# A change to a kernel

A Trainium2 kernel in raw Bass. Each change is traced through the code before it is run; then its result is given, and at the end why.

## The inputs

From the reference program:

~~~python
D_MODEL = 1024
BATCH = 1
SEQ = 512
DEPTH = 2
MEM_LEN = 256
N_EVEN = (DEPTH + 1) // 2
N_ODD = DEPTH // 2
MIX_WIDTH = D_MODEL
EPS = 1e-6
Q_BLOCK = 128
HGRN_DIM = 128
HGRN_WIDTH = MIX_WIDTH // 2
HGRN_HEADS = HGRN_WIDTH // HGRN_DIM
HGRN_CHUNK = 64
DIFF_WIDTH = MIX_WIDTH - HGRN_WIDTH
DIFF_HEADS = 4
DIFF_V_DIM = DIFF_WIDTH // DIFF_HEADS
DIFF_QK_DIM = DIFF_V_DIM // 2
FOX_WIDTH = MIX_WIDTH // 2
FOX_HEADS = 8
FOX_DIM = FOX_WIDTH // FOX_HEADS
CONV_CH = MIX_WIDTH - FOX_WIDTH
CONV_WIDTH = 31
XATTN_HEADS = 4
XATTN_DIM = D_MODEL // XATTN_HEADS
D_FF = 2816
EVEN_IN = 4 * HGRN_WIDTH + 3 * DIFF_WIDTH
EVEN_SPLITS = [HGRN_WIDTH, 2 * HGRN_WIDTH, 3 * HGRN_WIDTH, 4 * HGRN_WIDTH,
               4 * HGRN_WIDTH + DIFF_WIDTH, 4 * HGRN_WIDTH + 2 * DIFF_WIDTH]
ODD_IN = 3 * FOX_WIDTH + FOX_HEADS + 2 * CONV_CH
ODD_SPLITS = [FOX_WIDTH, 2 * FOX_WIDTH, 3 * FOX_WIDTH, 3 * FOX_WIDTH + FOX_HEADS,
              3 * FOX_WIDTH + FOX_HEADS + CONV_CH]
~~~

The reference program's inputs, by name, type and shape:

~~~text
x: float32 [1, 512, 1024]
mem: float32 [1, 256, 1024]
ffn_norm_pre: float32 [2, 2, 1024]
ffn_norm_post: float32 [2, 2, 1024]
ffn_w_gate: float32 [2, 2, 1024, 2816]
ffn_w_up: float32 [2, 2, 1024, 2816]
ffn_w_down: float32 [2, 2, 2816, 1024]
mix_norm_pre: float32 [2, 1024]
mix_norm_post: float32 [2, 1024]
even_w_in: float32 [1, 1024, 3584]
even_w_out: float32 [1, 1024, 1024]
hgrn_lb_logits: float32 [1, 512]
hgrn_norm_g: float32 [1, 512]
diff_lambda: float32 [1, 4, 64]
diff_norm_g: float32 [1, 512]
odd_w_in: float32 [1, 1024, 2568]
odd_w_out: float32 [1, 1024, 1024]
fox_f_bias: float32 [1, 8]
conv_w: float32 [1, 31, 512]
conv_b: float32 [1, 512]
conv_ln_g: float32 [1, 512]
conv_ln_b: float32 [1, 512]
xattn_norm_pre: float32 [2, 1024]
xattn_norm_post: float32 [2, 1024]
mem_norm_g: float32 [2, 1024]
xattn_w_q: float32 [2, 1024, 1024]
xattn_w_kv: float32 [2, 1024, 2048]
xattn_w_o: float32 [2, 1024, 1024]
~~~

## The kernel

This version passes the check below. Parts that the changes do not touch are left out, as marked.

~~~python
import math
from collections import Counter
import numpy as np
import concourse.bass as bass
from concourse import mybir
D = 1024
SEQ = 512
MEM = 256
FF = 2816
DEPTH = 2
assert (DEPTH + 1) // 2 == 1
P = 128
KT = D // P
# ... lines 14 to 17 left out
GC = 512
PK = 2
RAW_SLOTS = 4
SPLIT_SLOTS = 4
# ... lines 22 to 34 left out
MEM_G, HGRN_G, DIFF_G, CONV_B, LN_G, LN_B, CONV_TAPS = 64, 80, 84, 88, 92, 96, 100
# ... lines 36 to 47 left out
def stages():
    out = []
    def ffn(l, j):
        for n, (_, ng) in enumerate(FF_GROUPS):
            out.append(("gate_up", l, (j, n), ng, KT // PK))
            if n < len(FF_GROUPS) - 1:
                out.append(("quads", l, (j, n), 1, len(quad_pieces())))
            else:
                out.append(("down", l, (j, n), 2, ng))
    for l in range(DEPTH):
        ffn(l, 0)
        out.append(("even_in", l, None, 7, 4) if l % 2 == 0 else ("odd_in", l, None, 6, 4))
        late = l % 2
        out.append(("kv", l, None, KV_GROUPS - late, 2))
        out.append(("mix_out", l, "late_kv" if late else None, 2, 4))
        out.append(("xq", l, None, 2, 4))
        out.append(("xo", l, None, 2, 4))
# ... lines 65 to 73 left out
def build(nc, A, out):
    f32, f32r, bf16, i8 = mybir.dt.float32, mybir.dt.float32r, mybir.dt.bfloat16, mybir.dt.int8
    ALU, ACT, AX = mybir.AluOpType, mybir.ActivationFunctionType, mybir.AxisListType
    MUL, ADD, SUB = ALU.mult, ALU.add, ALU.subtract
# ... lines 78 to 80 left out
    def place(name, shape, dt=f32, at=None, size=FLOAT):
        n = (int(np.prod(shape[1:])) * size + 31) // 32 * 32
        if at is None:
            at = top[0]
            top[0] += n
        assert at + n <= nc.sbuf_usable_end, (name, at + n - nc.sbuf_usable_end)
        return nc.alloc_sbuf_tensor_at(name, shape, dt, offset=at)
# ... lines 88 to 95 left out
    raw = place("raw", [P, RAW_SLOTS, PK, GC])
    whi = place("whi", [P, SPLIT_SLOTS, PK, GC], f32r)
    wlo = place("wlo", [P, SPLIT_SLOTS, PK, GC], f32r)
# ... lines 99 to 106 left out
    ones = place("ones", [P, P])
# ... lines 108 to 111 left out
    result_squares = place("result_squares", [P, TT, 2])
    h_squares = place("h_squares", [P, TT])
    var_in = place("var_in", [P, TT])
    rstd_in = place("rstd_in", [P, TT])
    rstd_in_hi = place("rstd_in_hi", [P, TT], f32r)
    rstd_in_lo = place("rstd_in_lo", [P, TT], f32r)
    ident_r = place("ident_r", [P, P], f32r)
    negmax = place("negmax", [P, 2, 2])
    rowsum = place("rowsum", [P, 2, 2])
    recip = place("recip", [P, 2, 2])
    lam = place("lam", [P, 8])
    tile_decay = place("tile_decay", [P, 4, TT])
    fbias = place("fbias", [FOX_HEADS, 8])
    head_sel = place("head_sel", [FOX_HEADS, FOX_HEADS, P], f32r)
    ident_bf = place("ident_bf", [P, P], bf16, size=2)
    causal_neg = place("causal_neg", [P, P], bf16, size=2)
    level_mask = place("level_mask", [P, len(LEVELS) + 1, P], i8, size=1)
    top[0] = (top[0] + 511) // 512 * 512
    w_at = top[0]
    at = lambda n: w_at + n * FLOAT
# ... lines 132 to 193 left out
    PS = nc.alloc_psum_tensor("ps", [P, 8, 512], f32)
    flat = lambda t: t.rearrange("p a b -> p (a b)")
    paired = lambda t: t.rearrange("p (a b) n -> p a (b n)", b=2)
    blocks_of = lambda b0, b1: PS[:, b0:b1, :].rearrange("p a (b j) -> p (a b) j", j=P)
    def sem(name):
        return nc.alloc_semaphore(name)
    x_loaded = [sem("first_half_loaded"), sem("second_half_loaded")]
    mem_loaded, rows_loaded, rest_loaded, small_loaded, stored = map(sem, (
# ... lines 202 to 207 stand in the diff
        "consts_ready", "tables_ready", "vec_ready", "rest_ready", "mem_squared", "mem_scaled", "memT_ready", "lam_exp"))
    transposed, x_transposed, post_gain_loaded, post_gain_used = map(sem, (
        "transposed", "x_transposed", "post_gain_loaded", "post_gain_used"))
    h_ready, xhi_ready, xlo_ready, m_hi_ready, m_lo_ready = map(sem, (
        "h_ready", "xhi_ready", "xlo_ready", "m_hi_ready", "m_lo_ready"))
    h_squared, ring_squared, ring_summed = map(sem, ("h_squared", "ring_squared", "ring_summed"))
    var_ready, rstd_ready, rstd_in_split, mean_ready, spread_ready, spread_used = map(sem, (
        "var_ready", "rstd_ready", "rstd_in_split", "mean_ready", "spread_ready", "spread_used"))
    gate_scaled, up_scaled, gate_silu, product_ready, sums_ready, mid_hi_ready, mid_lo_ready = map(sem, (
        "gate_scaled", "up_scaled", "gate_silu", "product_ready", "sums_ready", "mid_hi_ready", "mid_lo_ready"))
    w11_loaded, w12_loaded, w21_loaded, combined, product_done, product_read, product_copied = map(sem, (
        "w11_loaded", "w12_loaded", "w21_loaded", "combined", "product_done", "product_read", "product_copied"))
    tile_done, y_ready, y_squared, proj_ready, v_ready, y_mixed = map(sem, (
        "tile_done", "y_ready", "y_squared", "proj_ready", "v_ready", "y_mixed"))
    scores_ready, negmax_ready, exp_done, probs_ready = map(sem, (
        "scores_ready", "negmax_ready", "exp_done", "probs_ready"))
    probsT_ready, probsT_copied, o_ready, o_copied = map(sem, (
        "probsT_ready", "probsT_copied", "o_ready", "o_copied"))
    head_scaled, kv_copied, recip_ready = sem("head_scaled"), sem("kv_copied"), sem("recip_ready")
    half_read = sem("half_read")
    squares_added = sem("squares_added")
    pT_hi_ready, pT_lo_ready, xv_hi_ready, xv_lo_ready = map(sem, (
        "pT_hi_ready", "pT_lo_ready", "xv_hi_ready", "xv_lo_ready"))
    xk_hi_ready, xk_lo_ready, xq_hi_ready, xq_lo_ready = map(sem, (
        "xk_hi_ready", "xk_lo_ready", "xq_hi_ready", "xq_lo_ready"))
    softplus_ready, level_diff, level_exp, level_ready, level_scores, level_merged = map(sem, (
        "softplus_ready", "level_diff", "level_exp", "level_ready", "level_scores", "level_merged"))
    decay_ready, cross_ready, cross_scores, cross_copied, cum_ready, cum_hi_ready, cum_lo_ready = map(sem, (
        "decay_ready", "cross_ready", "cross_scores", "cross_copied", "cum_ready", "cum_hi_ready", "cum_lo_ready"))
    sigmoid_ready, conv_ready, conv_added, conv_summed, conv_centred, conv_scaled = map(sem, (
        "sigmoid_ready", "conv_ready", "conv_added", "conv_summed", "conv_centred", "conv_scaled"))
    y_silu, cv_scaled = sem("y_silu"), sem("cv_scaled")
    input_var_ready, input_rstd_ready, rows_scaled = map(sem, ("input_var_ready", "input_rstd_ready", "rows_scaled"))
    STAGES = stages()
# ... lines 242 to 253 left out
    def straight(kind, ng):
        return A_GROUPS if kind == "even_in" else ng
    def group_pieces(kind, g, n, arg=None):
        return 1 if kind == "odd_in" and ODD_COLS[g][0] == "c_f" else \
            n + 2 if arg == "late_kv" and g == 0 else n
    total_pieces = sum(group_pieces(kind, g, n, arg) for kind, _, arg, ng, n in STAGES for g in range(ng))
# ... lines 260 to 262 left out
        return kind in ("even_in", "odd_in", "xq") or (kind == "gate_up" and arg[1] == 0)
# ... lines 264 to 266 left out
    def ends_sublayer(kind, arg):
        return kind in ("mix_out", "xo", "down")
    def post_gain_rows(kind, l, arg):
        if kind == "down":
            return A["ffn_norm_post"][l, arg[0]:arg[0] + 1]
        return A["mix_norm_post" if kind == "mix_out" else "xattn_norm_post"][l:l + 1]
    def post_scale(kind):
        return 2.0 if kind == "down" else 1.0
    def scaled_rows(kind, l, arg):
        return kind == "gate_up" and (l, arg[0]) != (0, 0)
    def opens_scaled(n_stage):
        return n_stage + 1 < len(STAGES) and STAGES[n_stage + 1][0] == "gate_up"
    def opens(n_stage):
        return n_stage + 1 < len(STAGES)
# ... lines 281 to 284 left out
    raw_of, raw_split, passes = [], [], []
    for kind, _, arg, ng, n in STAGES:
        if kind != "quads":
            for _ in range(sum(group_pieces(kind, g, n, arg) for g in range(ng))):
                raw_of.append(len(raw_split))
                raw_split.append(len(raw_of) - 1)
            continue
        place_of = lambda name, q: len(raw_of) + piece_of(quad_units().index((name, q)))
        passes.append((len(raw_of), len(raw_split), FF_GROUPS[arg[1]][0]))
        raw_split += [place_of("B22", min(q + 1, QUADS - 1)) for q in range(0, QUADS, 2)]
        raw_of += [None] * n
    pass_of = {base: k for k, (base, _, _) in enumerate(passes)}
    units_at = {base + i: (k, units) for k, (base, _, _) in enumerate(passes) for i, units in enumerate(quad_pieces())}
# ... lines 298 to 302 left out
    def product_out(k, name):
        pairs = sum(opening(i) for i in range(k))
# ... lines 305 to 316 left out
    def sum_made(k, name, q):
        return len(SUMS) * k + 1 + SUMS.index(name if name == "T1" else name + (" late" if q == QUADS - 1 else " early"))
    def loaded_corners(k):
        return 16 * QUADS * (k + 1)
    def mid_number(l, j, g):
        return N_FF * (2 * l + j) + g
    def unit_source(k, name, q):
        first_raw = passes[k][1]
# ... lines 325 to 330 stand in the diff
            for i in range(group_pieces(kind, g, n, arg)):
                gated = kind == "gate_up" or from_h(kind, arg)
                first = gain_of(kind, l, arg) if gated else None
                wide = column_name(kind, g) == "c_f"
                piece_gain.append(None if not gated else [first + k for k in range(KT)] if wide else
                                  [first + PK * i + k for k in range(PK)])
    assert len(piece_gain) == total_pieces
    def piece_rows(t, slot, n):
        return t[:, slot].rearrange("p a (b n) -> p (a b) n", n=PK * GC // n)
    class Engine:
# ... lines 341 to 356 left out
        def group_done(self):
            self.eng.wait_ge(pieces_used, self.piece + SPLIT_SLOTS)
# ... lines 359 to 365 left out
    def _(sp):
# ... lines 367 to 381 left out
        def load(n, halves):
            slot = n % RAW_SLOTS
            if n >= RAW_SLOTS:
                sp.wait_ge(lo_made, raw_split[n - RAW_SLOTS] + 1 + RAW_SLOTS)
            for dst, src in halves(slot):
                sp.dma_start(dst, src).then_inc(raw_full[slot], 16)
        def load_corners(k, l, j, corners=range(3)):
            base, _, q0 = passes[k]
# ... lines 390 to 392 left out
            else:
                sp.wait_ge(lo_made, passes[k - 1][0] + len(quad_pieces()) + RAW_SLOTS)
                if q0 == 0:
                    sp.wait_ge(pieces_used, base - 4 * FF_GROUPS[0][1] + 1 + SPLIT_SLOTS)
# ... lines 397 to 401 left out
        def last_corner(w, k0, n):
            def halves(slot):
                for i in range(n):
                    yield raw[:, slot, i, :], w[k0 + 2 * i * P:k0 + (2 * i + 1) * P, GC:D]
            def columns_of(slot):
                for i in range(2):
                    c = slice(i * 256, (i + 1) * 256)
                    yield raw[:, slot, 0, c], w[k0:k0 + P, GC + i * 256:GC + (i + 1) * 256]
            return halves if n == 2 else columns_of
        def two_rows(w, k0, c0):
            def halves(slot):
                for i in range(2):
                    yield raw[:, slot, i, :], w[(k0 + i) * P:(k0 + i + 1) * P, c0:c0 + GC]
            return halves
        def gate_and_up(l, j, kp, c0):
            def halves(slot):
                for i, name in enumerate(("ffn_w_gate", "ffn_w_up")):
                    w = A[name][l, j].rearrange("(k p) n -> p k n", p=P)
                    yield raw[:, slot, :, i * 256:(i + 1) * 256], w[:, 2 * kp:2 * kp + 2, bass.ds(c0, 256)]
            return halves
        def four_rows(w, k0, c0):
            def halves(slot):
                dst = raw[:, slot].rearrange("p a (b n) -> p (a b) n", n=256)
# ... lines 425 to 428 left out
        def forget_rows(w, c0):
            def halves(slot):
                dst = raw[:, slot].rearrange("p a (b n) -> p (a b) n", n=P)
# ... lines 432 to 436 left out
        for kind, l, arg, ng, np_ in STAGES:
            first_piece = piece
            if kind == "gate_up":
                j, n = arg
                g0 = FF_GROUPS[n][0]
                for g in range(ng):
                    for kp in range(4):
# ... lines 444 to 447 left out
                        if loads == RAW_SLOTS:
# ... lines 449 to 451 left out
                        if piece and piece + 4 * ng in pass_of and g == (2 if n == 0 else 1) and kp < 3:
                            load_corners(pass_of[piece + 4 * ng], l, j, (kp,))
                    if g == ng - 1 and not piece:
                        load_corners(0, l, j)
                piece += 4 * ng
                continue
            if kind == "quads":
# ... lines 459 to 463 left out
                piece += np_
                continue
            for g in range(ng):
                for n_piece in range(group_pieces(kind, g, np_, arg)):
# ... lines 468 to 471 left out
                    elif kind == "down":
                        j, n = arg
                        src = two_rows(A["ffn_w_down"][l, j], 2 * FF_GROUPS[n][0] + 2 * kp, g * GC)
                    elif kind == "kv":
                        src = four_rows(A["xattn_w_kv"][l], 4 * kp, g * 256)
                    elif kind == "even_in":
                        src = two_rows(A["even_w_in"][l // 2], 2 * kp, EVEN_COLS[g][1])
                    elif kind == "odd_in":
# ... lines 480 to 489 left out
            if ends_sublayer(kind, arg):
                sp.wait_ge(pieces_used, first_piece + 1 + SPLIT_SLOTS)
# ... lines 492 to 495 left out
        assert piece == total_pieces
# ... lines 497 to 502 left out
    def _(pool):
# ... lines 504 to 510 left out
        E.run(g.memset(ones[:], 1.0))
# ... lines 512 to 549 left out
        for n_stage, (kind, l, arg, ng, np_) in enumerate(STAGES):
            base_piece = E.piece
            E.piece += sum(group_pieces(kind, g_, np_, arg) for g_ in range(ng))
            if from_h(kind, arg) and not scaled_rows(kind, l, arg):
                power(TT, 0, rstd_in, var_in)
            if base_piece == 0:
                power(MT, 8)
            if kind == "even_in":
                make_tables()
                power(16)
                for _ in range(4):
# ... lines 561 to 563 left out
            elif kind == "odd_in":
                E.await_(conv_ready)
                for c in range(1, CONV_T):
                    E.await_(conv_ready)
                    if c > 1:
                        E.own()
                    E.run(g.tensor_tensor(ring[:, 0, :], conv[:, 0, :] if c == 1 else ring[:, 0, :], conv[:, c, :],
                                          ADD), conv_added)
# ... lines 572 to 578 stand in the diff
                input_power(1)
                power(1, 2)
                power(1, 3)
                input_power(2)
                input_power(3)
            elif ends_sublayer(kind, arg):
                for t in range(TT):
                    power(1, t)
    @block.scalar
    def _(act):
        E = Engine(act, scalar_step)
        a = nc.scalar.activation
        def split(n):
            slot = n % SPLIT_SLOTS
            if raw_of[n] is None:
                split_units(n, slot)
                return
            from_slot = raw_of[n] % RAW_SLOTS
# ... lines 597 to 602 stand in the diff
            hi, full = piece_rows(whi, slot, len(gains)), piece_rows(raw, from_slot, len(gains))
            for k, c in enumerate(gains):
                last = a(hi[:, k, :], full[:, k, :], ACT.Copy, scale=vec[:, c:c + 1])
            last.then_inc(hi_made, 1)
        def split_units(n, slot):
            k, units = units_at[n]
            _, first_raw, _ = passes[k]
            for i, (name, q) in enumerate(units):
                if name == "B11":
                    act.wait_ge(w11_loaded, loaded_corners(k))
                elif name == "B21":
                    act.wait_ge(w21_loaded, loaded_corners(k))
                elif name == "B22":
                    at_raw = first_raw + q // 2
                    act.wait_ge(raw_full[at_raw % RAW_SLOTS], 32 * (at_raw // RAW_SLOTS + 1))
# ... lines 618 to 621 left out
                last = a(whi[:, slot, i, :], unit_source(k, name, q), ACT.Copy)
            last.then_inc(hi_made, 1)
        def split_next():
            if E.piece + LOOKAHEAD < total_pieces:
                split(E.piece + LOOKAHEAD)
            E.piece += 1
        def open_hi(t, bank, bs=(0, 1)):
            for b in bs:
                E.await_(x_transposed)
                E.run(a(xhi[:, 4 * b:4 * b + 4, tile(t)], x_unit(bank, t, b), ACT.Copy), xhi_ready)
        def square_h(t, scratch):
            E.run(a(scratch, h[:, t, :], ACT.Square, scale=1.0 / math.sqrt(D), accum_out=h_squares[:, t:t + 1]), h_squared)
        def square_result(kind, bank, t, g):
            src = PS[:, bank + t, :]
            if kind == "down":
# ... lines 637 to 641 left out
            E.run(a(y_scratch[:, n % 2, :], src, ACT.Square, scale=post_scale(kind) / math.sqrt(D),
                    accum_out=result_squares[:, t, g:g + 1]), y_squared)
        def square_tile(kind, bank, t, done):
            if t == TT - 1:
                act.wait_ge(pieces_used, done)
            elif kind != "down":
                E.await_(tile_done)
            square_result(kind, bank, t, 1)
        def close_sublayer(kind, n, n_stage):
            first, second = 4 * (E.group % 2), 4 * ((E.group + 1) % 2)
            done = E.piece + SPLIT_SLOTS
            split_next()
            if kind != "down":
# ... lines 655 to 657 left out
            for _ in range(n - 4):
                split_next()
            E.group += 2
            if kind == "down":
# ... lines 662 to 666 left out
            if not opens(n_stage):
# ... lines 668 to 670 left out
            def scale_rows(t):
                E.await_(input_rstd_ready)
                E.run(a(y_rows[:, t, :], h[:, t, :], ACT.Copy, scale=rstd_in[:, t:t + 1]), rows_scaled)
            if opens_scaled(n_stage):
# ... lines 675 to 719 left out
        def input_hi(k, ready=None):
            if ready is not None:
                E.await_(ready)
            E.run(a(xhi[:, k, :], y[:, k, :], ACT.Copy), xhi_ready)
        softplus_last = [None]
        def softplus_step(n):
# ... lines 726 to 729 left out
            elif n == 1:
                E.run(a(soft[:], soft[:], ACT.Exp, scale=-1.0))
            elif n == 2:
                E.run(a(soft[:], soft[:], ACT.Ln, bias=ones[:, 0:1]), softplus_ready)
            if n < 3:
                softplus_last[0] = E.last
        def memory_input(l, ks=range(KT)):
            for k in ks:
                E.run(a(m_hi[l % 2][:, k, :], memT[:, k, :], ACT.Copy,
                        scale=vec[:, MEM_G + l * KT + k:MEM_G + l * KT + k + 1]), m_hi_ready)
# ... lines 740 to 751 left out
        def normalize_fox(i):
            E.await_(recip_ready)
            nk = (i % TT + 1) * P
            for m in range(2):
                part = fox_probs[0][:, i % 2, m, 0:nk]
                E.run(a(part, part, ACT.Copy, scale=recip[:, i % 2, m:m + 1]), probs_ready)
        def copy_kv(l, g):
            k = x_k[l % 2][:, 2 * g:2 * g + 2, :] if g < 4 else x_v[l % 2][:, :, (g - 4) * 256:(g - 3) * 256]
            E.run(a(k, PS[:, 7, :].rearrange("p (a n) -> p a n", n=256), ACT.Copy), kv_copied)
        def attention(n_steps, n_blocks, o_copy, exponents, probsT, meanwhile=None, kv_layer=None, started=False,
# ... lines 762 to 764 left out
            for i in range(n_steps + 2):
# ... lines 766 to 769 left out
                if i >= 2:
                    E.await_(o_ready)
                    dst, src = o_copy(i - 2)
                    E.run(a(dst, src, ACT.Copy), o_copied)
                if 1 <= i <= n_steps:
# ... lines 775 to 778 left out
                    E.run(a(probsT[:, 0:n, :], blocks_of(4, 6)[:, 0:n, :], ACT.Copy), probsT_copied)
                if normalize is not None and 2 <= i < n_steps:
                    normalize(i)
                if kv_layer is not None and i - 1 in kv_at and kv_at.index(i - 1) % 2 == 1:
                    n = kv_at.index(i - 1)
                    act.wait_ge(pieces_used, base + n + 1 + SPLIT_SLOTS)
# ... lines 785 to 799 left out
        assert r == MEM_G
# ... lines 801 to 825 left out
        for n_stage, (kind, l, arg, ng, np_) in enumerate(STAGES):
            base_piece = E.piece
# ... lines 828 to 830 left out
            if kind == "gate_up":
                for g in range(ng):
# ... lines 833 to 846 left out
                    if arg[1] == len(FF_GROUPS) - 1:
                        act.wait_ge(product_ready, mids)
                        a(plain_hi[:, 2 * g:2 * g + 2, :], paired(mid[:, 4:8, :]), ACT.Copy).then_inc(mid_hi_ready, 2)
                        continue
                    sums += 1
                    if g == ng - 1:
                        split_next()
                    act.wait_ge(product_ready, mids)
                    a(mid_hi[:, g, 4:7, :], mid[:, 4:7, :], ACT.Copy).then_inc(mid_hi_ready, 1)
                    if g == ng - 1:
                        split_next()
                    act.wait_ge(sums_ready, sums)
                    a(mid_hi[:, g, 0:4, :], mid[:, 0:4, :], ACT.Copy).then_inc(mid_hi_ready, 1)
                E.made[mid_hi_ready.name] = 2 * mids
                E.last = (mid_hi_ready, 2 * mids)
                E.group += ng
                continue
            if kind == "quads":
                k = pass_of[base_piece - 2]
                def copy(name):
                    if opening(k):
                        src, dst, done = product_at(k, name, E.group)
                        if done is None:
                            act.wait_ge(pieces_used, passes[k][0] + len(quad_pieces()) + SPLIT_SLOTS)
                        else:
                            act.wait_ge(product_done, DONE * k + done)
                        E.run(a(dst, src, ACT.Copy), product_copied)
# ... lines 874 to 889 left out
            for g in range(straight(kind, ng)):
                bank = 4 * (E.group % 2)
                if ends_sublayer(kind, arg) and g == 1:
                    close_sublayer(kind, np_, n_stage)
                    continue
                for kp in range(3 if arg == "late_kv" else 0, group_pieces(kind, g, np_, arg)):
# ... lines 896 to 905 left out
                    if kind == "xq" and g == 0 and 1 <= kp <= MT:
                        act.wait_ge(kv_copied, KV_GROUPS * (l + 1))
                        E.run(a(xv_hi[l % 2][:, kp - 1, :], x_v[l % 2][:, kp - 1, :], ACT.Copy), xv_hi_ready)
                    if kind == "xq" and g == 0 and kp == MT + 1:
                        E.run(a(xk_hi[:], x_k[l % 2][:, 0:TT, :], ACT.Copy), xk_hi_ready)
# ... lines 911 to 921 left out
                if ends_sublayer(kind, arg):
                    continue
                if name in TOKEN_MAJOR:
                    dst = {"a_i": a_v, "b_v": b_v, "c_v": c_v}[name]
                    E.group_done()
                    for t in range(TT):
                        if name == "c_v" and t % 2:
                            continue
                        E.run(a(dst[:, t, :], PS[:, bank + t, :], ACT.Copy, scale=rstd_in[:, t:t + 1]), v_ready)
# ... lines 931 to 933 left out
                else:
                    E.await_(proj_ready)
                    if name == "a_f":
                        E.run(a(a_k[:], a_b[:], ACT.Sigmoid, scale=-1.0))
                    elif name == "a_g":
                        E.run(a(a_g[:], a_g[:], ACT.Silu))
                    elif name == "d_g":
                        E.run(a(sg[:], sg[:], ACT.Sigmoid), sigmoid_ready)
                    elif kind == "xq" and g == 0:
                        for n in (slice(0, 2), slice(2, 4)):
                            E.run(a(xq_hi[:, n, :], x_q[l % 2][:, n, :], ACT.Copy), xq_hi_ready)
                    elif name == "c_f":
                        E.run(a(c_z[:, 1, :], c_z[:, 0, :], ACT.Abs))
                        E.own()
                        E.run(a(c_z[:, 1, :], c_z[:, 1, :], ACT.Exp, scale=-1.0))
                        E.own()
                        E.run(a(c_z[:, 1, :], c_z[:, 1, :], ACT.Ln, bias=ones[0:FOX_HEADS, 0:1]), softplus_ready)
                        E.await_(cum_ready)
                        E.run(a(cum_hi[:], c_z[:, 0, :], ACT.Copy), cum_hi_ready)
                E.group += 1
            if kind == "even_in":
# ... lines 955 to 966 left out
                E.run(a(lv[:, 0, :], flat(a_b[:]), ACT.Exp), decay_ready)
# ... lines 968 to 976 left out
                for t in range(TT):
                    E.run(a(b_v[:, t, :], PS[:, b_bank + t, :], ACT.Copy, scale=rstd_in[:, t:t + 1]), v_ready)
                E.release_banks()
                E.group += 1
                def copy_cross(pair):
                    E.await_(cross_scores)
                    for n in range(2):
                        E.run(a(cross[:, CROSS_SLOT[2 * pair + n], 0:6, :],
                                blocks_of(3 * pair, 3 * pair + 3)[:, 6 * n:6 * n + 6, :], ACT.Copy), cross_copied)
                def copy_o(hd):
                    E.await_(o_ready)
                    E.run(a(y[:, hd, :], PS[:, O_BANK[hd], :], ACT.Copy), o_copied)
# ... lines 989 to 1013 left out
            if kind == "odd_in":
# ... lines 1015 to 1027 left out
                for c in range(CONV_T):
                    E.await_(conv_scaled)
                    E.run(a(conv[:, c, :], conv[:, c, :], ACT.Silu, scale=vec[:, LN_G + c:LN_G + c + 1],
                            bias=vec[:, LN_B + c:LN_B + c + 1]), y_silu)
                    E.own()
                    E.run(a(xhi[:, 4 + c, :], conv[:, c, :], ACT.Copy), xhi_ready)
                act.wait_ge(pieces_used, E.piece + 1 + SPLIT_SLOTS)
                copy_kv(l, KV_GROUPS - 1)
            if kind == "xq":
                o0 = E.seen[o_ready.name]
                def output_hi(n):
                    b, m = divmod(n, 2)
                    E.await_(o_ready)
                    E.run(a(xhi[:, 4 * (b // 2) + 2 * m:4 * (b // 2) + 2 * m + 2, TOKENS[b % 2]],
                            PS[:, 6 + m, :].rearrange("p (a j) -> p a j", j=HALF), ACT.Copy), xhi_ready)
                for i in range(8):
# ... lines 1044 to 1048 left out
                    E.run(a(pT_hi[l % 2][:, i // 2 % 2, :, i % 2 * P:(i % 2 + 1) * P],
                            blocks_of(4, 6)[:, 4 * (i % 2):4 * (i % 2) + 4, :], ACT.Copy), pT_hi_ready)
                    if i + 2 < 8:
                        exponents(i + 2)
                for n in range(5, 8):
                    output_hi(n)
    @block.vector
    def _(dve):
        E = Engine(dve, vector_step)
# ... lines 1058 to 1063 stand in the diff
                for i, (name, q) in enumerate(units):
                    last = v.tensor_tensor(wlo[:, slot, i, :], unit_source(k, name, q), whi[:, slot, i, :].bitcast(f32), SUB)
                last.then_inc(lo_made, 1)
                return
            from_slot = raw_of[n] % RAW_SLOTS
            gains = piece_gain[n]
            if gains is None:
                v.tensor_tensor(flat(wlo[:, slot]), flat(raw[:, from_slot]), flat(whi[:, slot]).bitcast(f32),
                                SUB).then_inc(lo_made, 1)
                return
            lo, hi, full = [piece_rows(t, at_slot, len(gains)) for t, at_slot in ((wlo, slot), (whi, slot), (raw, from_slot))]
# ... lines 1075 to 1077 left out
            last.then_inc(lo_made, 1)
        def split_next():
            if E.piece + LOOKAHEAD < total_pieces:
                split(E.piece + LOOKAHEAD)
            E.piece += 1
        def variance(src, n, cols):
            E.run(v.tensor_scalar(var[:, 0:cols], src, 1.0 / n, EPS, MUL, ADD), var_ready)
# ... lines 1085 to 1097 left out
        def input_variance():
            E.await_(h_squared, TT)
            E.run(v.tensor_scalar(var_in[:], h_squares[:], EPS, None, ADD), var_ready)
# ... lines 1101 to 1112 left out
        def reads_of(k, group):
            def read(name):
                src, dst, done = product_at(k, name, group)
                if done is None:
                    dve.wait_ge(pieces_used, passes[k][0] + len(quad_pieces()) + SPLIT_SLOTS)
# ... lines 1118 to 1121 left out
                elif E.made[product_read.name]:
                    dve.wait_ge(product_read, E.made[product_read.name])
                E.run(v.tensor_tensor(dst, src, dst, ADD), product_read)
            return lambda name: None if opening(k) and name in COPIES else read(name)
        late = QUADS - 1
        def t1_sums(k):
            dve.wait_ge(w11_loaded, loaded_corners(k))
            dve.wait_ge(w12_loaded, loaded_corners(k))
            E.run(v.tensor_tensor(flat(w12[:]), flat(w12[:]), flat(w11[:]), SUB), combined)
        def t2_sums(k, q0, n):
            base, first_raw, _ = passes[k]
            at_raw = first_raw + q0 // 2
            dve.wait_ge(lo_made, base + piece_of(quad_units().index(("T1", q0 + n - 1))) + 1 + RAW_SLOTS)
            dve.wait_ge(combined, len(SUMS) * k + 1)
            dve.wait_ge(raw_full[at_raw % RAW_SLOTS], 32 * (at_raw // RAW_SLOTS + 1))
            E.run(v.tensor_tensor(w12[:, q0:q0 + n, :], raw[:, at_raw % RAW_SLOTS, 0:n, :], w12[:, q0:q0 + n, :], SUB), combined)
        def t3_sums(k, q0, n):
            dve.wait_ge(lo_made, passes[k][0] + piece_of(quad_units().index(("B11", q0 + n - 1))) + 1 + RAW_SLOTS)
            dve.wait_ge(combined, sum_made(k, "T2", q0))
            E.run(v.tensor_tensor(w11[:, q0:q0 + n, :], w12[:, q0:q0 + n, :], w11[:, q0:q0 + n, :], SUB), combined)
        def t4_sums(k, q0, n):
            dve.wait_ge(lo_made, passes[k][0] + piece_of(quad_units().index(("B21", q0 + n - 1))) + 1 + RAW_SLOTS)
            E.run(v.tensor_tensor(w21[:, q0:q0 + n, :], w21[:, q0:q0 + n, :], w12[:, q0:q0 + n, :], SUB), combined)
        def quads(k):
# ... lines 1146 to 1175 left out
        def close_sublayer(kind, n, n_stage):
            first, second = 4 * (E.group % 2), 4 * ((E.group + 1) % 2)
            done = E.piece + SPLIT_SLOTS
            def add(t, g, bank):
                y_tile = y_rows[:, t, columns(g)]
                E.run(v.tensor_tensor(y_tile, PS[:, bank + t, :], y_tile, ADD), y_ready)
            def result_variance(t):
                E.await_(y_squared)
                E.run(v.scalar_tensor_tensor(out=var[:, t:t + 1], in0=result_squares[:, t, 0:1],
                                             scalar=EPS * post_scale(kind) ** 2, in1=result_squares[:, t, 1:2],
                                             op0=ADD, op1=ADD), var_ready)
            def gained(t, g, bank):
                y_tile = y_rows[:, t, columns(g)]
                src = y_tile if kind == "down" else PS[:, bank + t, :]
# ... lines 1190 to 1196 left out
            def add_second(t):
                if kind != "down":
# ... lines 1199 to 1205 left out
            def weigh(t):
                result_variance(t)
                made = gained(t, 1, second)
                if kind != "down":
# ... lines 1210 to 1214 left out
            def update(t, made, parts=1):
                dve.wait_ge(*made)
                E.await_(rstd_ready)
                for n_part in range(parts):
                    part = h[:, t, n_part * D // parts:(n_part + 1) * D // parts]
                    E.run(v.scalar_tensor_tensor(out=part, in0=y_rows[:, t, n_part * D // parts:(n_part + 1) * D // parts],
                                                 scalar=rstd[:, t:t + 1], in1=part, op0=MUL, op1=ADD), h_ready)
            if kind == "down":
# ... lines 1223 to 1233 left out
            if kind != "down":
                E.release_banks()
                E.group += 1
            for _ in range(n - 4):
                split_next()
            if kind != "down":
                E.seen[tile_done.name] += TT - 1
            if not opens(n_stage):
# ... lines 1242 to 1249 left out
            def row_variance(t):
                E.await_(h_squared)
                E.run(v.tensor_scalar(var_in[:, t:t + 1], h_squares[:, t:t + 1], EPS, None, ADD), input_var_ready)
            if opens_scaled(n_stage):
# ... lines 1254 to 1293 left out
        def softmax_of(nk_of, differential, probs, reciprocal_only=False):
# ... lines 1295 to 1298 left out
            def normalize(i):
# ... lines 1300 to 1306 left out
                if differential:
                    E.run(v.tensor_scalar(p1, p1, recip[:, j, 1:2], lam[:, 6:7], MUL, MUL))
                    E.own()
                    E.run(v.scalar_tensor_tensor(out=p0, in0=p0, scalar=recip[:, j, 0:1], in1=p1,
                                                 op0=MUL, op1=ADD), probs_ready)
# ... lines 1312 to 1333 left out
        dve.wait_ge(consts_ready, 1).then_inc(lo_made, RAW_SLOTS)
# ... lines 1335 to 1344 left out
        def lambda_sums():
# ... lines 1346 to 1348 left out
            E.run(v.tensor_reduce(out=lam[:, 0:2], in_=lam_in[:, 0:4:2, :], axis=AX.X, op=ADD), lam_exp)
        def memory_variance():
            E.await_(mem_squared, 3)
            E.run(v.tensor_scalar(var[:, 8:8 + MT], lam[:, 4:6], 1.0 / D, EPS, MUL, ADD), var_ready)
            E.run(v.tensor_tensor(lam[:, 7:8], lam[:, 3:4], lam[:, 2:3], SUB))
            E.own()
            E.run(v.tensor_scalar(lam[:, 6:7], lam[:, 7:8], -LAM_INIT, None, ADD))
# ... lines 1356 to 1360 left out
        def memory_copy(bank):
            E.await_(transposed)
            E.run(v.tensor_copy(memT[:].rearrange("p a b -> p (a b)"), flat(PS[:, bank:bank + 4, :])), memT_ready)
# ... lines 1364 to 1396 left out
        for n_stage, (kind, l, arg, ng, np_) in enumerate(STAGES):
            base_piece = E.piece
# ... lines 1399 to 1483 left out
            for g in range(straight(kind, ng)):
# ... lines 1485 to 1559 left out
                else:
# ... lines 1561 to 1564 left out
                    scale = {"c_q": 0.125}.get(name, 0.0625 if kind == "xq" else None)
# ... lines 1566 to 1586 left out
            if kind == "even_in":
# ... lines 1588 to 1610 left out
                def level_sub(n):
                    L = LEVELS[n]
# ... lines 1613 to 1620 left out
                def level_mul(n):
                    L = LEVELS[n]
                    E.await_(level_exp)
                    dl, dr = halves(lv[:, n % 2, :], L)
                    kl, _ = halves(flat(a_k[:]), L)
                    _, qr = halves(flat(a_q[:]), L)
# ... lines 1627 to 1706 left out
            if kind == "odd_in":
# ... lines 1708 to 1719 left out
                assert next(conv_left, None) is None
                for c in range(1, CONV_T):
# ... lines 1722 to 1724 left out
                    E.run(v.tensor_tensor(ring[:, 0, :], ring[:, 0, :], ring[:, c, :], ADD), squares_added)
# ... lines 1726 to 1760 left out
    def _(pe):
# ... lines 1762 to 1767 left out
        def kv_piece(l, base, i):
            g, kp = divmod(i, 2)
            weights(base + i)
            if kp == 0:
                if g == KV_GROUPS - 1 and l % 2:
                    pass
                elif g:
# ... lines 1775 to 1778 left out
            slot = (base + i) % SPLIT_SLOTS
            wh, wl = [t[:, slot].rearrange("p a (b n) -> p (a b) n", n=256) for t in (whi, wlo)]
# ... lines 1781 to 1805 left out
        def column_sums(bank, c0, tile, start, stop):
            for t in range(TT):
                last = mm(PS[:, bank, c0 + t:c0 + t + 1], tile[:, t * P:(t + 1) * P], ones[:, 0:1],
# ... lines 1809 to 1836 left out
        def quads(k, m0):
# ... lines 1838 to 1844 left out
            def step(unit, t, block, bank, fresh, frees=False, ends=False):
# ... lines 1846 to 1849 left out
                slot, i = (base + n) % SPLIT_SLOTS, quad_pieces()[n].index((name, q))
# ... lines 1851 to 1853 left out
                opening = mm(out, hi, wlo[:, slot, i, :], start=fresh, stop=False, skip_group_check=True)
# ... lines 1855 to 1861 left out
                elif ends:
                    last.then_inc(product_done, 1)
                    held[0] = frees
                elif frees:
# ... lines 1866 to 1900 left out
        def last_group(bank, n_kp, src_hi, src_lo, ready, opens, rows):
            base, lead = E.piece, n_kp - SPLIT_SLOTS
            def piece(kp, tiles):
                weights(base + kp)
                ready(kp)
                return token_major((base + kp) % SPLIT_SLOTS, kp, n_kp, bank, src_hi, src_lo, tiles)
# ... lines 1907 to 1931 left out
        def first_group(ended, rows=False):
# ... lines 1933 to 1935 left out
            def piece(kp, toks, start=False, stop=False):
                slot = (base + kp) % SPLIT_SLOTS
                for i in range(PK):
                    k = PK * kp + i
                    for c in range(4):
                        cols = slice(c * P, (c + 1) * P)
                        last = three(PS[:, bank + c, toks], whi[:, slot, i, cols], wlo[:, slot, i, cols],
# ... lines 1943 to 1977 left out
        def attention(n_steps, scores, blocks, pv, buffers=fox_probs, meanwhile=None, kv_layer=None, kv_started=False,
                      kv_at=range(KV_PIECES)):
            probs, _ = buffers
            e0 = E.seen[exp_done.name]
            c0, o0 = E.seen[probsT_copied.name], E.seen[o_copied.name]
            for i in range(n_steps):
                bl = blocks(i)
                E.await_(probs_ready, len({m for m, _ in bl}))
# ... lines 1986 to 2002 left out
            if kv_layer is not None:
                E.piece += len(kv_at)
                E.await_(kv_copied)
            E.seen[exp_done.name] = e0 + 2 * n_steps
            E.seen[probsT_copied.name] = c0 + n_steps
            E.seen[o_copied.name] = o0 + n_steps
            pe.wait_ge(exp_done, e0 + 2 * n_steps)
# ... lines 2010 to 2015 stand in the diff
                for c in range(4):
                    cols = slice(c * P, (c + 1) * P)
                    last = three(PS[:, bank + c, 0:n], whi[:, slot, i, cols], wlo[:, slot, i, cols],
                                 src_hi[:, k, :], src_lo[:, k, :], kp + i == 0, kp == n_kp - 1 and i == PK - 1)
            return last
        def token_major(slot, kp, n_kp, bank, src_hi, src_lo, tiles):
            for i in range(PK):
                k = 2 * kp + i
                for t in tiles:
                    toks = slice(t * P, (t + 1) * P)
                    last = three(PS[:, bank + t, :], src_hi[:, k, toks], src_lo[:, k, toks],
                                 whi[:, slot, i, :], wlo[:, slot, i, :], kp + i == 0,
                                 kp == n_kp - 1 and i == PK - 1)
            return last
        def forget_gates(slot, bank):
            w = [t[:, slot].rearrange("p a (b n) -> p (a b) n", n=P) for t in (whi, wlo)]
# ... lines 2032 to 2036 left out
        pe.wait_ge(consts_ready, 1).then_inc(pieces_used, SPLIT_SLOTS)
# ... lines 2038 to 2057 left out
        for n_stage, (kind, l, arg, ng, np_) in enumerate(STAGES):
# ... lines 2059 to 2063 left out
            elif kind in ("mix_out", "xo"):
                E.seen[xlo_ready.name] += KT
            x_ready = E.seen[xlo_ready.name] - KT
            if kind == "gate_up":
                def body(base, group):
                    bank = 4 * (group % 2)
                    for kp in range(4):
                        weights(base + kp)
                        pe.wait_ge(xlo_ready, x_ready + 2 * kp + 2)
                        slot = (base + kp) % SPLIT_SLOTS
# ... lines 2074 to 2077 left out
                for q in range(ng):
# ... lines 2079 to 2091 left out
            if kind == "quads":
                quads(pass_of[E.piece], mid_number(l, arg[0], FF_GROUPS[arg[1]][0]))
                continue
            if kind == "down":
                m0 = mid_number(l, arg[0], FF_GROUPS[arg[1]][0])
            for g in range(straight(kind, ng)):
# ... lines 2098 to 2103 left out
                n_kp = group_pieces(kind, g, np_, arg)
# ... lines 2105 to 2107 left out
                if ends_sublayer(kind, arg) and g == 1:
                    if arg == "late_kv":
                        E.await_(kv_copied)
                    if kind == "down":
                        last_group(bank, n_kp, plain_hi, plain_lo,
                                   lambda kp: pe.wait_ge(mid_lo_ready, 2 * (m0 + kp + 1)), opens(n_stage), opens_scaled(n_stage))
                    else:
                        last_group(bank, n_kp, xhi, xlo, lambda kp: pe.wait_ge(xlo_ready, x_ready + 2 * kp + 2),
                                   opens(n_stage), opens_scaled(n_stage))
# ... lines 2117 to 2121 left out
                for n_piece in range(n_kp):
# ... lines 2123 to 2130 left out
                    slot = E.piece % SPLIT_SLOTS
                    if kind == "down":
# ... lines 2133 to 2187 left out
            if kind == "even_in":
# ... lines 2189 to 2192 left out
                def b_piece(p):
# ... lines 2194 to 2197 left out
                    slot = (base + p) % SPLIT_SLOTS
# ... lines 2199 to 2202 left out
                for n in range(len(LEVELS) + 1):
# ... lines 2204 to 2210 left out
                    for half in range(2):
                        if n >= 1:
                            pe.wait_ge(level_merged, 2 * n - 1 + half)
                        for b in range(8 * half, 8 * half + 8):
                            tok = slice(b * P, (b + 1) * P)
                            lhs, rhs = (lv[:, n % 2, tok],) * 2 if n < len(LEVELS) else \
                                (flat(a_k[:])[:, tok], flat(a_q[:])[:, tok])
# ... lines 2218 to 2224 left out
                assert b_bank == 4
# ... lines 2226 to 2235 left out
                def head_output(hd):
                    for i in range(TT):
                        terms = [(cross[:, CROSS_SLOT[hd], n, :], j) for n, (ii, j) in enumerate(CROSS) if ii == i]
                        terms.append((scoresT[:, 4 * hd + i, :], i))
# ... lines 2240 to 2368 left out
~~~

## The check

Each version is built for the chip and then run in the instruction-level simulator with its race detector on. The run must end, and the outputs must be finite and agree with the reference within bounds. A version can fail by a data race, a semaphore race, a deadlock, NaN or inf, wrong values, a read of memory that it has not written, or a refusal by the build. The simulator fills memory that was never written with NaN and refuses most reads of bytes that still belong to an earlier tile. The race detector takes semaphore waits and drains, with what follows from them, as order. Queue order serves between TensorE's matmuls and transposes, except in the row-tile case below; on another engine it does not order a compute instruction's write after an earlier compute instruction's read, whatever the distance. It also counts as data races, when nothing orders them, two engines on one PSUM bank and 32-partition quadrant, reads included; two matmuls from different row tiles of one tiling mode into one bank and quadrant; and two Pool instructions in which different Q7 cores both read or both write the same 16 partitions, the cores being counted from each operand's start partition. A wait on an engine's compute instruction covers its earlier compute instructions. Most reads of SBUF or PSUM bytes last written under another tensor's name are refused, padding included.

## Change 1, to the kernel above

~~~diff
--- before.py
+++ after.py
@@ -202,6 +202,7 @@
         "mem_loaded", "rows_loaded", "rest_loaded", "small_loaded", "stored"))
     raw_full = [sem(f"raw_full{i}") for i in range(RAW_SLOTS)]
     hi_made, lo_made, pieces_used = map(sem, ("hi_made", "lo_made", "pieces_used"))
+    raw_added = [sem(f"raw_added{i}") for i in range(SPLIT_SLOTS)]
     bank_free = [sem("even_banks_free"), sem("odd_banks_free")]
     vector_step, scalar_step, pool_step = map(sem, ("vector_step", "scalar_step", "pool_step"))
     consts_ready, tables_ready, vec_ready, rest_ready, mem_squared, mem_scaled, memT_ready, lam_exp = map(sem, (
@@ -325,6 +326,14 @@
         if name == "B22":
             return raw[:, (first_raw + q // 2) % RAW_SLOTS, q % 2, :]
         return {"B11": w11, "T3": w11, "B21": w21, "T4": w21, "T1": w12, "T2": w12}[name][:, q, :]
+    by_dma = []
+    for kind, _, arg, ng, n in STAGES:
+        for g in range(ng):
+            for i in range(group_pieces(kind, g, n, arg) if kind != "quads" else n):
+                by_dma.append(kind == "down" and i % 2 == 1)
+    assert len(by_dma) == total_pieces
+    def added_before(n):
+        return sum(by_dma[m] for m in range(n % SPLIT_SLOTS, n, SPLIT_SLOTS))
     piece_gain = []
     for kind, l, arg, ng, n in STAGES:
         for g in range(ng):
@@ -572,7 +581,14 @@
                 power(TT)
                 E.made[ring_summed.name] += CONV_T
                 E.seen[ring_squared.name] += CONV_T
-            elif ends_sublayer(kind, arg) and opens_scaled(n_stage):
+            if kind == "down":
+                for g_ in range(ng):
+                    for kp in range(1, np_, 2):
+                        n = base_piece + np_ * g_ + kp
+                        slot, j = n % SPLIT_SLOTS, arg[0]
+                        pool.wait_ge(hi_made, n + 1)
+                        g.dma_start(wlo[:, slot], raw[:, raw_of[n] % RAW_SLOTS], accum_op=ADD).then_inc(raw_added[slot], 16)
+            if ends_sublayer(kind, arg) and opens_scaled(n_stage):
                 power(1, 0)
                 input_power(0)
                 power(1, 1)
@@ -597,6 +613,8 @@
             act.wait_ge(raw_full[from_slot], 32 * (raw_of[n] // RAW_SLOTS + 1))
             act.wait_ge(pieces_used, n + 1)
             gains = piece_gain[n]
+            if by_dma[n]:
+                a(flat(wlo[:, slot]), flat(raw[:, from_slot]), ACT.Copy, scale=-1.0)
             if gains is None:
                 a(flat(whi[:, slot]), flat(raw[:, from_slot]), ACT.Copy).then_inc(hi_made, 1)
                 return
@@ -1058,6 +1076,9 @@
         v = nc.vector
         def split(n):
             slot = n % SPLIT_SLOTS
+            if by_dma[n]:
+                dve.wait_ge(raw_added[slot], 16 * (added_before(n) + 1)).then_inc(lo_made, 1)
+                return
             dve.wait_ge(hi_made, n + 1)
             if raw_of[n] is None:
                 k, units = units_at[n]
@@ -2010,6 +2031,8 @@
             pe.wait_ge(o_copied, o0 + n_steps)
         def weights(n):
             pe.wait_ge(lo_made, n + 1 + RAW_SLOTS)
+            if by_dma[n]:
+                pe.wait_ge(raw_added[n % SPLIT_SLOTS], 16 * (added_before(n) + 1))
         def feature_major(slot, kp, n_kp, bank, src_hi, src_lo, k_of, n=SEQ):
             for i in range(PK):
                 k = k_of(kp, i)
~~~

### Trace

1. The diff, hunk by hunk.
 - Four semaphores `raw_added[0..3]`, one per split slot.
 - A list `by_dma`, true for odd `i` within each group of a "down" stage, and `added_before(n)`, the number of such earlier pieces in the same slot.
 - Pool: for each "down" stage, waits on `hi_made` and SBUF-to-SBUF accumulating DMAs `raw` -> `wlo[:, slot]`, +16 on `raw_added[slot]`. The old `elif` becomes `if`.
 - Scalar: an extra write of `wlo[:, slot]` with scale -1.0 before the `whi` copy.
 - Vector: for these pieces, the subtraction becomes `dve.wait_ge(raw_added[slot], ...).then_inc(lo_made, 1)`.
 - TensorE: `weights(n)` gains a wait on `raw_added`.

2. Piece numbering. `total_pieces` sums `group_pieces`, which for "quads" returns n, and `by_dma` adds n entries there. For "down", `arg` is a tuple, so `group_pieces` returns `np_`. With `np_` = 5 and base b that gives b+1, b+3, b+6, b+8, the same odd i in both groups. `base_piece` is taken before `E.piece` grows. The sets agree. "down" pieces have a non-None `raw_of` and gain None, so the scalar path reaches the plain `whi` copy.

3. Arithmetic. `wlo` is float32r, so writing -raw rounds it to -whi, the rounding of the `whi` copy with its sign changed. Adding raw gives raw - whi, the value of the removed subtraction. Is the DMA legal? The Trainium skill's DMA page ties accumulate and cast to the GpSimd queue and counts a float32r destination as a cast. The issuer is `g`, used in Pool for `g.memset` and `g.tensor_tensor`, and the new loops use `g_`, so the name survives. Both sides are [128, 2, 512] in SBUF. Nothing printed shows a builder refusal of accumulate with cast.

4. Accesses to `wlo[slot]`. Does Scalar overwrite bytes TensorE still reads? It first waits `pieces_used, n + 1`. With the initial 4 increments, this means piece n-4 is used. TensorE had waited for the low part of n-4, so that writer is covered too. The DMA waits `hi_made, n + 1`; the increment is on the `whi` copy, which follows the `wlo` write, and a wait on it covers the earlier instruction. For piece n+4, the next writer of the slot follows `pieces_used >= n + 5`, hence TensorE's wait on `raw_added` for n. These accesses are ordered.

5. `raw_added` values. For slot 1 with earlier DMA pieces 1 and 5, for example, a third waits for 48. Can two DMAs of one slot be in flight, with mixed partial increments? The DMA of n+4 needs `hi_made >= n + 5`, which needs TensorE to finish n, which needs the full 16 of n. The DVE wait for n comes before its `lo_made` increment, which TensorE also awaits. Each wait has one generation of increments.

6. Can Pool close a cycle? In "down" it issues all DMAs before its `power(1, t)` work. Those powers serve a variance that follows the second result group, which needs all the down pieces anyway. Scalar produces the high parts without awaiting this sublayer's powers in the printed `split_next` lines. A gate_up stage stands just before each "down", and its only Pool power is at `arg[1] == 0`. The first-stage memory power precedes the first down; its DVE partner's place is left out. No cycle is shown. The `elif` to `if` change leaves branch selection as it was, since even_in and odd_in do not end sublayers.

7. `raw` reuse. SP waits `lo_made, raw_split[n - RAW_SLOTS] + 1 + RAW_SLOTS`. For a DMA piece, that increment follows the DVE wait for all 16 completions, so the DMA's read of `raw` has finished. That holds if the count really names that piece, so the count needs its own test.

8. `lo_made` is now fed by two classes of DVE instruction. Even pieces have `v.tensor_tensor(...).then_inc(lo_made, 1)`, which fires on completion. Odd down pieces have a bare wait with `.then_inc(lo_made, 1)`. Take down pieces m (kp = 0) and m+1 (kp = 1). DVE issues the subtraction of m, over 1024 fp32 elements per partition, then the wait for m+1. `lo_made` stands at m+4 before either, and consumers of m wait for m+5.

9. Can the wait's increment come first? Scalar can make high parts m and m+1 while DVE is busy, because it needs only `pieces_used`, `raw_full` and its own order. Pool can then finish the DMA of m+1, which needs `hi_made >= m + 2` and nothing from DVE for m. `raw_added` may thus be satisfied when DVE starts subtraction m. The next DVE split has no wait for m's completion.

10. What orders the two increments? The Trainium skill's PSUM page says the sequencer waits only for dispatch of earlier engine instructions, and that an increment on a sequencer instruction is no completion signal. A drain would be one, and none stands here. So `lo_made` can become m+5 from piece m+1 while subtraction m is still running. TensorE's `pe.wait_ge(lo_made, n + 1 + RAW_SLOTS)` for m then passes. Its added `raw_added` wait applies only to `by_dma` pieces, so m has no second guard. SP's wait for m's raw slot can pass the same way while the subtraction reads `raw`.

11. Does the existing `dve.wait_ge(consts_ready, 1).then_inc(lo_made, RAW_SLOTS)` answer this? It stands before all subtractions, so no unfinished `lo_made` producer precedes it. The order wait-then-subtraction is harmless: the subtraction cannot start before the wait passes. Only subtraction-then-wait is exposed, and it occurs from the first down stage on. The check's rule that a wait on an engine's compute instruction covers its earlier compute instructions would close it only if a bare wait counts as such an instruction. The page on sequencer instructions speaks against that.

12. Weighing. Indices, arithmetic, slot reuse, DMA generations and Pool order hold. The fault found is that the `lo_made` wait for an even down piece can be met by the increment of the next odd piece. Stale `wlo` or overwritten `raw` would be its consequence, so the semaphore race ranks first. It depends on the bare wait being treated as sequencer work, which leaves a large chance of a pass. The forecast is a semaphore race on `lo_made`.

Verdict before the run: it fails with a semaphore race (chance of passing: 44 in 100).

### Result

The version failed with a semaphore race.

~~~text
SemaphoreRace: DVE (I-5274) increments semaphore 112:lo_made from 71 to 72 and is not ordered after SP (I-344)'s wait for it >= 70, which can be met by DVE (I-5271) (incremented it to 70) and also by this update: on hardware the wait may pass after either.
~~~

## Trying a fix

Step 10 found this. I-5274 (71 to 72) is likely piece 67's bare DVE wait, I-5271 (to 70) likely piece 65's; neither is ordered behind unfinished subtractions. SP's wait for 70 can thus count it. The bare increment must wait for all earlier `lo_made` increments.

~~~diff
--- before.py
+++ after.py
@@ -1078,4 +1078,5 @@
             slot = n % SPLIT_SLOTS
             if by_dma[n]:
+                dve.wait_ge(lo_made, n + RAW_SLOTS)
                 dve.wait_ge(raw_added[slot], 16 * (added_before(n) + 1)).then_inc(lo_made, 1)
                 return
~~~

Before piece n the count is `RAW_SLOTS` plus n, so the new wait passes only once every earlier subtraction has finished. Each bare increment then follows all those that a lower wait counts, and later subtractions start after it. DVE waits only for its own issued work, so no cycle arises. The remaining risks are a split outside the printed order and a fault in the accumulating DMA that the first report hid. Chance of passing: 80 in 100.

The patched version passed the check.

The pass bears out the cause: with bare increments held behind the earlier ones, the race on `lo_made` is gone and none shows behind it. The patch cures the fault, though it was not run on a chip. The DMA split stays; DVE gives up queueing work behind an unfinished subtraction at an odd down piece. The counts in the message give pieces 67 and 65. That piece 65's increment is a bare wait too was a guess resting on left-out lines: it may as well be a subtraction's, and the race needs only piece 67's to be bare.

## Why change 1 failed

The rule is from the Trainium skill's PSUM page: a sequencer instruction waits only for dispatch of earlier engine work, so its increment is no completion signal for work that its engine has neither waited for nor drained. Before the change every split raised `lo_made` on completion of a DVE instruction, in queue order. A chip would be exposed too (not run): TensorE's `lo_made` wait for an even piece can be met by the next odd one, while `wlo` is half written.

The trace in hindsight. Step 10 decided it, and it named SP's wait too, though for an even piece, while the reported one is for piece 65.

Step 4 goes too far in calling the writer of piece n-4 covered: where that writer is a subtraction, TensorE's wait on `lo_made` can be one that step 10 shows can pass early, and then that wait does not order Scalar's write of `wlo` after it.

Step 5 is false in its example, "earlier DMA pieces 1 and 5": both belong to the opening `gate_up` stage, where `by_dma` is False. The 48 for a third DMA piece in a slot is right, and nothing rests on the example.

The result settles the doubt of steps 11 and 12: the checker does not take such a wait as covering earlier DVE work. Step 2's `np_` of 5 was assumed, and step 6 left the memory power's DVE partner open on left-out lines; the patched version keeps that Pool order and passes, so no deadlock lay there.

To carry over. When a change moves one of an engine's increments of a shared counting semaphore from a compute instruction to a bare wait, check whether that increment can land before the completion increments of the compute instructions ahead of it.
